# Early-head attention outputs: half-sums joined on ACT and DVE before one store to DRAM, with the prologue pacing of the attention loop retuned

A Trainium2 kernel in Tile, reviewed for correctness before it was run.

## The reference

~~~python
import math
import jax, jax.numpy as jnp
from jax import lax
import numpy as np
D_MODEL = 1024
BATCH = 1
SEQ = 1024
DEPTH = 2
DEC_BATCH = 8
DEC_SEQ = 1
PAST_LEN = 1024
PAGE_SIZE = 128
N_MIXERS = 2
N_A = (DEPTH + 1) // 2
N_B = DEPTH // 2
D_RNN = D_MODEL
LRU_BLOCKS = 4
LRU_BW = D_RNN // LRU_BLOCKS
LRU_C = 8.0
CONV_W = 4
N_HEADS = 16
N_KV = 4
GROUP = N_HEADS // N_KV
HEAD_DIM = 64
Q_DIM = N_HEADS * HEAD_DIM
KV_DIM = N_KV * HEAD_DIM
QKV_DIM = Q_DIM + 2 * KV_DIM
WINDOW = 128
BLOCK = WINDOW
D_FF = 4 * D_MODEL
RMS_EPS = 1e-6
NEG_INF = -1e30
kernel_name = "hybrid_rglru_swa_sink_decoder_step"
def rms_norm(x, g):
    xf = x.astype(jnp.float32)
    y = xf * lax.rsqrt(jnp.mean(xf * xf, axis=-1, keepdims=True) + RMS_EPS)
    return (y * g.astype(jnp.float32)).astype(x.dtype)
def causal_conv(x, prev, w, b):
    t = x.shape[1]
    xp = jnp.concatenate([prev.astype(x.dtype), x], axis=1)
    y = xp[:, 0:t] * w[0]
    for k in range(1, CONV_W):
        y = y + xp[:, k:k + t] * w[k]
    return y + b, xp[:, t:]
def rg_lru(x, h0, w_a, b_a, w_x, b_x, lam):
    n, t, _ = x.shape
    f32 = jnp.float32
    xf = x.astype(f32)
    xb = xf.reshape(n, t, LRU_BLOCKS, LRU_BW)
    r = jax.nn.sigmoid(jnp.einsum('ntkb,kbc->ntkc', xb, w_a.astype(f32)).reshape(n, t, D_RNN) + b_a.astype(f32))
    i = jax.nn.sigmoid(jnp.einsum('ntkb,kbc->ntkc', xb, w_x.astype(f32)).reshape(n, t, D_RNN) + b_x.astype(f32))
    log_a = -LRU_C * r * jax.nn.softplus(-lam.astype(f32))
    a = jnp.exp(log_a)
    u = jnp.sqrt(-jnp.expm1(2.0 * log_a)) * (i * xf)
    def step(h, au):
        a_t, u_t = au
        h = a_t * h + u_t
        return h, h
    h_last, hs = lax.scan(step, h0.astype(f32), (a.swapaxes(0, 1), u.swapaxes(0, 1)))
    return hs.swapaxes(0, 1).astype(x.dtype), h_last.astype(h0.dtype)
def recurrent_block(x, h0, conv_prev, w_in, conv_w, conv_b, w_a, b_a, w_x, b_x, lam, w_out):
    u = x @ w_in
    gate, xr = jnp.split(u, 2, axis=-1)
    xc, conv_new = causal_conv(xr, conv_prev, conv_w, conv_b)
    y, h_new = rg_lru(xc, h0, w_a, b_a, w_x, b_x, lam)
    return (y * jax.nn.gelu(gate)) @ w_out, h_new, conv_new
def qkv_heads(x, w_qkv, q_g, k_g):
    n, t, _ = x.shape
    q, k, v = jnp.split(x @ w_qkv, [Q_DIM, Q_DIM + KV_DIM], axis=-1)
    q = rms_norm(q.reshape(n, t, N_KV, GROUP, HEAD_DIM), q_g)
    k = rms_norm(k.reshape(n, t, N_KV, HEAD_DIM), k_g)
    v = v.reshape(n, t, N_KV, HEAD_DIM)
    return q, k, v
def alibi_slopes():
    h = jnp.arange(1, N_HEADS + 1, dtype=jnp.float32)
    return jnp.exp2(-8.0 * h / N_HEADS).reshape(N_KV, GROUP)
def sink_attention(q, k, v, dist, mask, sinks):
    s = jnp.einsum('...qkgd,...skd->...kgqs', q, k).astype(jnp.float32) * (HEAD_DIM ** -0.5)
    s = s - alibi_slopes()[:, :, None, None] * dist.astype(jnp.float32)
    s = jnp.where(mask, s, NEG_INF)
    sink = sinks.astype(jnp.float32).reshape(N_KV, GROUP)[:, :, None, None]
    m = jnp.maximum(jnp.max(s, axis=-1, keepdims=True), sink)
    e = jnp.exp(s - m)
    p = e / (jnp.sum(e, axis=-1, keepdims=True) + jnp.exp(sink - m))
    return jnp.einsum('...kgqs,...skd->...qkgd', p.astype(v.dtype), v)
def swa_prompt(x, w_qkv, q_g, k_g, sinks, w_out, w_buf):
    n, t, _ = x.shape
    nb = t // BLOCK
    q, k, v = qkv_heads(x, w_qkv, q_g, k_g)
    qb = q.reshape(n, nb, BLOCK, N_KV, GROUP, HEAD_DIM)
    def with_prev(z):
        zb = z.reshape(n, nb, BLOCK, N_KV, HEAD_DIM)
        prev = jnp.pad(zb, ((0, 0), (1, 0), (0, 0), (0, 0), (0, 0)))[:, :-1]
        return jnp.concatenate([prev, zb], axis=2)
    qi = jnp.arange(BLOCK)[:, None]
    si = jnp.arange(2 * BLOCK)[None, :]
    dist = qi + BLOCK - si
    key_pos = jnp.arange(nb)[:, None, None] * BLOCK + si[None] - BLOCK
    mask = (dist >= 0) & (dist < WINDOW) & (key_pos >= 0)
    o = sink_attention(qb, with_prev(k), with_prev(v), dist, mask[:, None, None], sinks)
    y = o.reshape(n, t, Q_DIM) @ w_out
    return y, k[:, t - w_buf:], v[:, t - w_buf:]
def swa_sample(x, k_cache, v_cache, w_qkv, q_g, k_g, sinks, w_out):
    n, s, _ = x.shape
    w_buf = k_cache.shape[1]
    q, k, v = qkv_heads(x, w_qkv, q_g, k_g)
    k_all = jnp.concatenate([k_cache.astype(k.dtype), k], axis=1)
    v_all = jnp.concatenate([v_cache.astype(v.dtype), v], axis=1)
    q_pos = PAST_LEN + jnp.arange(s)
    k_pos = jnp.concatenate([PAST_LEN - w_buf + jnp.arange(w_buf), q_pos])
    dist = q_pos[:, None] - k_pos[None, :]
    mask = (dist >= 0) & (dist < WINDOW)
    o = sink_attention(q, k_all, v_all, dist, mask, sinks)
    y = o.reshape(n, s, Q_DIM) @ w_out
    return y, k_all[:, s:], v_all[:, s:]
def sq_relu_mlp(x, w_up, w_down):
    return jnp.square(jax.nn.relu(x @ w_up)) @ w_down
def setup_inputs(seed: int = 0) -> dict:
    key = jax.random.key(seed)
    ks = jax.random.split(key, 24)
    f32 = jnp.float32
    w_buf = min(WINDOW, PAST_LEN)
    def nrm(k, shape, scale):
        return jax.random.normal(k, shape, f32) * scale
    u = jax.random.uniform(ks[15], (N_A, D_RNN), f32, minval=0.9, maxval=0.999)
    a_base = u ** (1.0 / LRU_C)
    lam = jnp.log(a_base) - jnp.log1p(-a_base)
    return {
        "x_prompt": nrm(ks[0], (BATCH, SEQ, D_MODEL), 1.0),
        "x_sample": nrm(ks[1], (DEC_BATCH, DEC_SEQ, D_MODEL), 1.0),
        "state_rglru_h": nrm(ks[2], (N_A, DEC_BATCH, D_RNN), 0.5),
        "state_rglru_conv": nrm(ks[3], (N_A, DEC_BATCH, CONV_W - 1, D_RNN), 1.0),
        "cache_swa_k": nrm(ks[4], (N_B, DEC_BATCH, w_buf, N_KV, HEAD_DIM), 1.0),
        "cache_swa_v": nrm(ks[5], (N_B, DEC_BATCH, w_buf, N_KV, HEAD_DIM), 1.0),
        "norm_mix_g": 1.0 + nrm(ks[6], (DEPTH, D_MODEL), 0.02),
        "norm_mlp_g": 1.0 + nrm(ks[7], (DEPTH, D_MODEL), 0.02),
        "lru_w_in": nrm(ks[8], (N_A, D_MODEL, 2 * D_RNN), D_MODEL ** -0.5),
        "lru_conv_w": nrm(ks[9], (N_A, CONV_W, D_RNN), CONV_W ** -0.5),
        "lru_conv_b": nrm(ks[10], (N_A, D_RNN), 0.01),
        "lru_w_a": nrm(ks[11], (N_A, LRU_BLOCKS, LRU_BW, LRU_BW), LRU_BW ** -0.5),
        "lru_b_a": nrm(ks[12], (N_A, D_RNN), 0.01),
        "lru_w_x": nrm(ks[13], (N_A, LRU_BLOCKS, LRU_BW, LRU_BW), LRU_BW ** -0.5),
        "lru_b_x": nrm(ks[14], (N_A, D_RNN), 0.01),
        "lru_lambda": lam,
        "lru_w_out": nrm(ks[16], (N_A, D_RNN, D_MODEL), D_RNN ** -0.5),
        "attn_w_qkv": nrm(ks[17], (N_B, D_MODEL, QKV_DIM), D_MODEL ** -0.5),
        "attn_q_norm": 1.0 + nrm(ks[18], (N_B, HEAD_DIM), 0.02),
        "attn_k_norm": 1.0 + nrm(ks[19], (N_B, HEAD_DIM), 0.02),
        "attn_sinks": nrm(ks[20], (N_B, N_HEADS), 0.5),
        "attn_w_out": nrm(ks[21], (N_B, Q_DIM, D_MODEL), Q_DIM ** -0.5),
        "mlp_w_up": nrm(ks[22], (DEPTH, D_MODEL, D_FF), D_MODEL ** -0.5),
        "mlp_w_down": nrm(ks[23], (DEPTH, D_FF, D_MODEL), 0.7 * D_FF ** -0.5),
    }
def reference(x_prompt, x_sample, state_rglru_h, state_rglru_conv, cache_swa_k, cache_swa_v,
              norm_mix_g, norm_mlp_g,
              lru_w_in, lru_conv_w, lru_conv_b, lru_w_a, lru_b_a, lru_w_x, lru_b_x, lru_lambda, lru_w_out,
              attn_w_qkv, attn_q_norm, attn_k_norm, attn_sinks, attn_w_out,
              mlp_w_up, mlp_w_down):
    n_p = x_prompt.shape[0]
    w_buf = cache_swa_k.shape[2]
    yp, ys = x_prompt, x_sample
    h_p_list, c_p_list, k_p_list, v_p_list = [], [], [], []
    h_s_list, c_s_list, k_s_list, v_s_list = [], [], [], []
    for layer in range(DEPTH):
        j = layer // N_MIXERS
        hp = rms_norm(yp, norm_mix_g[layer])
        hs = rms_norm(ys, norm_mix_g[layer])
        if layer % N_MIXERS == 0:
            params = (lru_w_in[j], lru_conv_w[j], lru_conv_b[j], lru_w_a[j], lru_b_a[j],
                      lru_w_x[j], lru_b_x[j], lru_lambda[j], lru_w_out[j])
            h0 = jnp.zeros((n_p, D_RNN), state_rglru_h.dtype)
            c0 = jnp.zeros((n_p, CONV_W - 1, D_RNN), hp.dtype)
            mp, h_p, c_p = recurrent_block(hp, h0, c0, *params)
            ms, h_s, c_s = recurrent_block(hs, state_rglru_h[j], state_rglru_conv[j], *params)
            h_p_list.append(h_p); c_p_list.append(c_p)
            h_s_list.append(h_s); c_s_list.append(c_s)
        else:
            mp, k_p, v_p = swa_prompt(hp, attn_w_qkv[j], attn_q_norm[j], attn_k_norm[j],
                                      attn_sinks[j], attn_w_out[j], w_buf)
            ms, k_s, v_s = swa_sample(hs, cache_swa_k[j], cache_swa_v[j], attn_w_qkv[j], attn_q_norm[j],
                                      attn_k_norm[j], attn_sinks[j], attn_w_out[j])
            k_p_list.append(k_p); v_p_list.append(v_p)
            k_s_list.append(k_s); v_s_list.append(v_s)
        yp = yp + mp
        ys = ys + ms
        yp = yp + sq_relu_mlp(rms_norm(yp, norm_mlp_g[layer]), mlp_w_up[layer], mlp_w_down[layer])
        ys = ys + sq_relu_mlp(rms_norm(ys, norm_mlp_g[layer]), mlp_w_up[layer], mlp_w_down[layer])
    return (yp, ys,
            jnp.stack(h_p_list), jnp.stack(c_p_list), jnp.stack(k_p_list), jnp.stack(v_p_list),
            jnp.stack(h_s_list), jnp.stack(c_s_list), jnp.stack(k_s_list), jnp.stack(v_s_list))
_drawn_inputs = setup_inputs
def setup_inputs(seed=0):
    import zlib
    import numpy as np
    out = dict(_drawn_inputs(seed))
    spreads = {}
    factors = {'norm_mlp_g': 2.911,
     'lru_b_a': 25.613,
     'lru_b_x': 8.0,
     'attn_q_norm': 45.392,
     'attn_k_norm': 7.856,
     'attn_sinks': 200.0}
    for name, (base, spread) in spreads.items():
        noise = np.random.default_rng([zlib.crc32(name.encode()), seed]).standard_normal(out[name].shape)
        drawn = base * np.exp(spread * noise) if base else spread * noise
        out[name] = __import__('jax').numpy.asarray(drawn.astype(out[name].dtype))
    for name, factor in factors.items():
        out[name] = (out[name] * factor).astype(out[name].dtype)
    return out
~~~

## The kernel before

This version passed the check below.

Parts that the change does not touch are left out, as marked.

~~~python
import math
from contextlib import ExitStack
import numpy as np
import concourse.bass as bass
import concourse.tile as tile
from concourse import mybir
from concourse._compat import with_exitstack
F32 = mybir.dt.float32
F32R = mybir.dt.float32r
AF = mybir.ActivationFunctionType
ALU = mybir.AluOpType
PSUM = bass.MemoryType.PSUM
P = 128
D = 1024
M8 = D // P
SEQ = 1024
NS = 8
T = SEQ + NS
CH = T // 3
NCH = 3
DFF = 4096
NB = SEQ // P
HALF = T // 2
NCK = 5
NSP = [14, 15]
CHUNKS = [[range(3 * c, min(3 * c + 3, 14)) for c in range(NCK)],
          [[14, 0, 1]] + [range(3 * c - 1, 3 * c + 2) for c in range(1, NCK)]]
KEPT = [None, 14]
RQ = 2 * P * 3
QT = T // 4
KCOLS = [slice(c * CH, (c + 1) * CH) for c in range(NCH)]
QCOLS = [slice(0, 3 * P), slice(3 * P, 6 * P), slice(6 * P, T)]
NPAIR = DFF // (2 * P)
EPS = 1e-6
MASKED = 256.0 * 1e30
SLOPES = [2.0 ** (-8.0 * (h + 1) / 16.0) for h in range(16)]
HEAD_PERM = [((2 * (t // 4) + u) * 4 + t % 4) for t in range(8) for u in range(2)]
VEC = {}
# ... lines 39 to 47 left out
NVEC = _off
C_DIST, C_ID, C_BLK = 0, 256, 384
NCONST = 512
LRU = [(s[0], int(s[1])) for s in (
    "c1 c0 x4 g0 c2 c3 r0 c4 x5 s0 g1 c5 r1 x7 x6 s1 g2 r2 s2 c7 o5 c6 o0 o1 o3 g3 r3 s3 o6 o2 o4 o7").split()]
@with_exitstack
def trunk(ctx: ExitStack, tc: tile.TileContext, I, O):
    nc = tc.nc
    pe, act, dve, pool, sp = nc.tensor, nc.scalar, nc.vector, nc.gpsimd, nc.sync
    cp = ctx.enter_context(tc.tile_pool(name="cp", bufs=1))
    ap = ctx.enter_context(tc.tile_pool(name="ap", bufs=33))
    wp = ctx.enter_context(tc.tile_pool(name="wp", bufs=12))
    rp = ctx.enter_context(tc.tile_pool(name="rp", bufs=2))
# ... lines 61 to 65 left out
    def swap_banks(name):
        open_banks.close()
        psum["pool"] = open_banks.enter_context(tc.tile_pool(name=name, bufs=8, space=PSUM, reuse_waits="tile"))
    swap_banks("p0")
    def swap_small(name, bufs, width=CH):
# ... lines 71 to 73 left out
        small["pool"] = open_small.enter_context(tc.tile_pool(name=name, bufs=bufs, reuse_waits="tile"))
# ... lines 75 to 79 left out
    def A(s="a"):
        return ap.tile([P, T], F32, tag="A", name=nm(s))
    def W(s="w"):
        return wp.tile([P, T], F32, tag="W", name=nm(s))
    def S(s="s", n=CH):
        t = small["pool"].tile([P, small["width"]], F32, tag="S", name=nm(s))
        return t if n == small["width"] else t[:, :n]
    BANKS = {"N": 1, "P": 3, "S": 2, "T": 1, "O": 1}
    ring = ["P", "P", "P", "S", "S", "T", "O"]
    turn = [0]
    def B(tag=None):
# ... lines 91 to 93 left out
        return psum["pool"].tile([P, 512], F32, tag=tag, bufs=BANKS[tag], name=nm("b" + tag))
    def DB(tag):
        return psum["pool"].tile([P, 1024], F32, tag="D" + tag, bufs=2 if tag == "G" else 1, name=nm("bD"))
# ... lines 97 to 104 left out
    con = cp.tile([P, NCONST], F32, name="con")
    ones = cp.tile([P, P], F32, name="ones")
    pool.memset(ones, 1.0 / D)
    vec = cp.tile([P, NVEC], F32, name="vec")
    aux = cp.tile([P, CH], F32, name="aux")
# ... lines 110 to 121 left out
    def fetch(n):
        while len(raws) < min(n, len(units)):
# ... lines 124 to 127 left out
            if not direct:
                raws.append(small["pool"].tile([P, RQ], F32, tag="Q", name=nm("raw")))
            elif name[:2] == "ds" and j >= 2:
                raws.append(A("raw"))
            else:
                raws.append(rp.tile([P, D], F32, tag="R", name=nm("raw")))
# ... lines 134 to 257 left out
    def token_factors(ssq, out=None):
        ps = B("N")[:, :CH]
        with tc.high_priority():
            ssq.total(ps)
            return rstd_m2(ps, out)
    def norm_chunk(ssq, xs, gname, hs, c, engs=(dve, dve)):
        r = token_factors(ssq)
        for m in range(M8):
# ... lines 266 to 268 left out
    def pin_tables():
        tc.keep_in_program_order(act.preload_act_table_set("natural_log_exp_and_others"))
    def down_steps(w, srcs, xs, gname, hs, before=None, after=None, col=lambda m, k: k * P, early=0):
        for c in range(NCH):
            ssq = SumSq() if gname else None
# ... lines 274 to 290 left out
            if gname:
                norm_chunk(ssq, xs, gname, hs, c)
    def entry_steps(w, srcs, xs, gname, r, spill, before, after, early=(), grow=None):
        stats = []
        for c in range(NCH):
# ... lines 296 to 353 left out
    class TokenOps:
# ... lines 355 to 357 left out
        def make(self, name, js=range(4)):
            for j in js:
                self.ops[name].append(getattr(self, name)(*self.pairs[j], j))
        def early(self, m):
            j = m // 2
            if m < 4:
# ... lines 364 to 379 left out
        def T2(self, e, o, j):
            dve.tensor_tensor(e[:, H1], o[:, H1], e[:, H0], ALU.subtract)
            return op_of(e[:, H1], A, HALF)
        def T1(self, e, o, j):
            return op_of(e[:, H0], A if j else W, HALF)
        def T4(self, e, o, j):
            dve.tensor_tensor(o[:, H0], o[:, H0], e[:, H1], ALU.subtract)
            return op_of(o[:, H0], A, HALF)
    BY = {1: ("A11", "B11"), 2: ("A12", "B21"), 3: ("S4", "B22"), 4: ("A22", "T4"),
          5: ("S1", "T1"), 6: ("S2", "T2"), 7: ("S3", "T3")}
    LOOK = 4
    ORDER = (1, 2, 6, 7, 5, 4, 3)
    FINAL = (1, 2, 6, 7, 5, 3, 4)
    LASTS = (("up", NPAIR - 1), ("dn", 4 * NCK - 1))
    SOON = (8, 9, 10, 11, 12, 13, 15)
    PROG = [("up", q, i) for q in (0, 1) for i in (1, 2)] + [("up", q, i) for i in (3, 7, 6, 5, 4) for q in (0, 1)]
    PROG += [("up", q, i) for q in range(2, NPAIR) for i in (FINAL if ("up", q) in LASTS else ORDER)]
    NUP = len(PROG)
    PROG += [("dn", b, i) for b in range(4 * NCK) for i in (FINAL if ("dn", b) in LASTS else ORDER)]
    SUMS = {"S1": ("A21", "A22", ALU.add), "S2": ("S1", "A11", ALU.subtract),
# ... lines 400 to 469 left out
    PLACE = {n: slice(k * HALF, (k + 1) * HALF) for k, n in enumerate(("B11", "T3", "B21", "B22", "T1", "T2", "T4"))}
# ... lines 471 to 488 left out
    def sums_of(e, o, to):
        t = small["pool"].tile([P, T], F32, tag="U", name=nm("ts"))
# ... lines 491 to 503 left out
    def sums_kept(e, o, ops):
        t = small["pool"].tile([P, T], F32, tag="U", name=nm("ts"))
# ... lines 506 to 523 left out
    def mlp_products(layer, tok, pw, r, spill, acc, gnext, after):
# ... lines 525 to 534 left out
        for n, (kind, q, i) in enumerate(PROG):
# ... lines 536 to 555 left out
            d = z["g"] if i in (1, 5, 6) else z[7] if i == 4 else z.get(i, z["g"])
            with ExitStack() as s:
                if final and i != 1:
                    s.enter_context(tc.issue_after(last["product"]))
                last["product"] = product(d, alone, wt, (tok if up else ahead).ops[x] if up else ahead.ops[q // 4][x])
            e, o, g = z["e"], z["o"], inner(z["g"])
            e0, e1, o0, o1 = [quarters(t[:, h]) for t in (e, o) for h in (H0, H1)]
            if i in (1, 6, 5) or i == 3:
                t, f = {1: (e0, g), 6: (o0, g), 5: (o1, g), 3: (e1, inner(d))}[i]
                with tc.high_priority():
                    last["copy"] = act.copy(t, f).ins
            if i == 2:
                dve.tensor_tensor(e0, inner(d), e0, ALU.add)
# ... lines 569 to 581 left out
            elif ready:
                m, t = 2 * (q % 4) + (ready == "o"), z[ready]
                if q < 4 * NCK - 4:
                    pool.dma_start(acc[m], t, accum_op=ALU.add)
                else:
                    pool.dma_start(t, acc[m], accum_op=ALU.add)
                    xs[m] = t
            if i == (4 if 3 in z else 3):
# ... lines 590 to 597 left out
            if up and q == NPAIR - 1:
                k = ORDER.index(i)
                ahead.fetch(0, (3 if KEPT[layer] is None else 2) * (k + 1), n)
                ahead.split(n)
            elif not up:
                c, k = q // 4, 7 * (q % 4) + ORDER.index(i)
                ahead.split(n)
                if c + 1 < NCK:
                    ahead.fetch(c + 1, 8 * k // 20 if k <= 20 else 8 + 3 * (k - 20), n)
                else:
                    if k < rest:
                        raw.append(last_tile(k))
                    if k in (11, 15, 19, 23) and raw:
                        with tc.issue_after(last["copy"]):
                            hs.append(op_at(*raw.pop(0)))
        swap_banks(f"pd{layer}")
        swap_small(f"s{layer + 1}", *((9,) if layer else (8, QCOLS[0].stop)))
        ws = [unit(f"ds{layer}", j, min(2, rest - 1 - j)) for j in range(rest)]
        hn = [(A("hh"), A("hl")) for _ in range(M8)] if gnext else None
        run(down_steps(lambda m: ws, hs, xs, gnext, hn, after=after, col=lambda m, k: m * P))
        return hn
    def attention(hs):
        qg = cp.tile([P, 1], F32, name="qg")
        kg = cp.tile([P, 1], F32, name="kg")
        nsink = cp.tile([P, 16], F32, name="nsink")
        nsink_row = cp.tile([P, 1], F32, name="nsink_row")
# ... lines 624 to 631 left out
        den = [cp.tile([P, 4], F32, name=f"den{i}") for i in range(4)]
        fac = [cp.tile([P, 4 * NB], F32, name=f"fac{i}") for i in range(4)]
        fq = cp.tile([P, 2 * NB], F32, name="fq")
        halves = blk[:, 0:P:P // 2]
        def take_out(o):
            s, x = S("sq"), S("x")
            act.activation(s, o, AF.Square)
            act.copy(x, o)
            return s, x
        def qk_norm(sx, gcol):
# ... lines 642 to 648 left out
        qs = {}
        lower, upper = slice(0, P // 2), slice(P // 2, P)
        def parts(x):
            hi = S("hi")
            act.copy(r_(hi), x)
            dve.tensor_tensor(r_(x), x, hi, ALU.subtract)
            return hi, x
# ... lines 656 to 662 left out
        def q_take(t, c, ps):
# ... lines 664 to 672 left out
            if c == 2:
                for u in range(2):
                    h = slice(64 * u, 64 * u + 64)
                    dve.tensor_copy(qblk[h, :, p, u, i], ps[h, SEQ - sl.start:T - sl.start])
            for u, (own, other) in enumerate(((lower, upper), (upper, lower))):
                sp.dma_start(qs[t][u][own, sl], hi[own, :])
                sp.dma_start(qs[t][u][other, sl], lo[own, :])
            return s
        stq = {}
        def q_stats(t, c, s):
# ... lines 683 to 686 left out
            for b in (6, 7, 0, 1, 2, 3, 4, 5):
                r, j = divmod(b, 4)
                with ExitStack() as x:
                    if chain:
                        x.enter_context(tc.issue_after(chain))
                    chain = pe.matmul(st[32 * j:32 * j + 32, r * P:r * P + P], lhsT=blk[:, 0:P:4], rhs=ss[b // 3][:, b % 3 * P:b % 3 * P + P],
                                      start=True, stop=True).ins
            sb = S("sts", 256)
            act.copy(sb, st[:, 0:256])
            def rest():
                for r in range(2):
# ... lines 698 to 712 left out
        def k_evac(p, c, sx):
# ... lines 714 to 716 left out
            if c == 2:
                o = 2 * CH
                kout = S("kout")
                pool.tensor_copy(kout[:, :P], k[:, SEQ - P - o:SEQ - o])
                sp.dma_start(O["k"][p], kout[:, :P])
                pool.tensor_copy(ks[:, p, :], k[:, SEQ - o:T - o])
            for n, x in enumerate(parts(k)):
                for u, own in enumerate((lower, upper)):
                    for half in (lower, upper):
                        sp.dma_start(kst[p][u][n][half, cs(c)], x[own, :])
        done = set()
        def proj_steps(tag, w, cols, take, evac):
            ps = [B("P")[:, :sl.stop - sl.start] for sl in cols]
            for k in range(M8):
                if k == 2 and late:
                    late.pop()()
                for a, (wt, xt) in enumerate(passes(w, hs[k])):
                    for c, sl in enumerate(cols):
                        pe.matmul(ps[c], lhsT=r_(wt[:, k * P:k * P + P]), rhs=r_(xt[:, sl]),
                                  start=(k == 0 and a == 0), stop=(k == M8 - 1 and a == 2))
                    yield
            sx = [take(c, o) for c, o in enumerate(ps)]
            yield
            for c in range(NCH):
                evac(c, sx[c])
                yield
        v_tiles = [(W("vh"), W("vl")) for _ in range(2)]
        vnew = tc.dram_tile([2, D], F32, name="vnew")
        def vblk(b, p):
            return [x[:, b * P:b * P + P] for x in v_tiles[p]]
        def v_proj():
            w = [unit("v", 0, 1), unit("v", 1, 1)]
            def mms(o, sl):
                n = 0
                for k in range(M8):
                    wh, wl = w[k // 4]
                    xh, xl = hs[k]
                    ws = slice((k % 4) * 256, (k % 4) * 256 + 256)
                    for xt, wt in ((xh, wh), (xh, wl), (xl, wh)):
                        pe.matmul(o, lhsT=r_(xt[:, sl]), rhs=r_(wt[:, ws]), start=(n == 0), stop=(n == 3 * M8 - 1))
                        n += 1
            for b2 in range(NB // 2):
                ps = B("S")
                for j in range(2):
                    b = 2 * b2 + j
                    mms(ps[:, j * 256:j * 256 + 256], slice(b * P, b * P + P))
                for p in range(2):
                    v = ps.rearrange("p (b q d) -> p b q d", b=2, q=2)[:, :, p, :]
                    if p:
                        hi, lo = [x[:, 2 * b2 * P:2 * b2 * P + 2 * P].rearrange("p (b d) -> p b d", b=2) for x in v_tiles[p]]
                    else:
                        x = v_tiles[0][b2 // 2][:, b2 % 2 * 512:b2 % 2 * 512 + 512].rearrange("p (b a d) -> p b a d", b=2, a=4)
                        hi, lo = x[:, :, 0:4:3, :], x[:, :, 1:3, :]
                        v = v.rearrange("p b (u d) -> p b u d", u=2)
                    act.copy(r_(hi), v)
                    dve.tensor_tensor(r_(lo), v, hi, ALU.subtract)
                if b2 > 1:
                    stats0.pop()()
                if b2 == 3:
                    vo = S("vo")
                    act.copy(vo[:, :256], ps[:, 256:512])
                    sp.dma_start(O["v"], vo[:, :256])
            ps = B("T")
            mms(ps[:NS, :256], slice(SEQ, T))
            vo = S("vo")
            act.copy(vo[:NS, :256], ps[:NS, :256])
            sp.dma_start(vnew.rearrange("h (n j) -> (h n) j", n=4), vo[:NS, :256])
        bias2 = A("bias")
        ses = [W("se"), W("se")]
        ses = [x[:, h * 514:h * 514 + 514].rearrange("p (u k) -> p u k", u=2) for x in ses for h in range(2)]
        outs = {}
        ohl = {}
        halfsums = [tc.dram_tile([P, 2, 2, SEQ], F32, name=f"hs{q}") for q in range(2)]
        srcs = [None] * M8
        STEPS = [(t + i, b) for t in (0, 2) for b in range(NB) for i in range(2)] + [(t, b) for t in range(4, 8) for b in range(NB)]
        WAVE = [(k, m) for k in (0, 1, 4, 2) for m in range(3)] + [(0, 3)]
        WAVE += [(5, 0), (5, 1), (5, 2), (1, 3), (3, 0), (3, 1), (3, 2), (4, 3), (2, 3), (5, 3), (3, 3)] + [(6, m) for m in range(4)]
        osm = aux[:, 2 * P:2 * P + 8 * NS].rearrange("p (t n) -> p t n", t=8)
        live = {}
        def heads(t):
            p, i = divmod(t, 4)
            return [(2 * p + u) * 4 + i for u in range(2)]
        def stage_a(j):
            t, b = STEPS[j]
            p, i = divmod(t, 4)
            se, dn, s = ses[j % 4], den[j % 4], B("S")
            hd = heads(t)
            k0 = max(b - 1, 0) * P
            n = P if b == 0 else 2 * P
            f = fac[t % 4]
            for u in range(2):
                o = (j % 2) * 512 + u * 256
                pool.tensor_scalar(bias2[:, o + 256 - n:o + 256], distM[:, 256 - n:256], f[:, 2 * NB + 2 * b + u:2 * NB + 2 * b + u + 1],
                                   0.25 * SLOPES[hd[u]], ALU.mult, ALU.mult)
            pool.tensor_copy(se[:, :, 256], nsink[:, hd[0]:hd[1] + 1:4])
            for u in range(2):
                for a, y in enumerate(kst[p][u]):
                    pe.matmul(s[:, u * 256:u * 256 + 256], lhsT=r_(qs[t][u][:, b * P:b * P + P]), rhs=r_(y[:, k0:k0 + 256]),
                              start=(a == 0), stop=(a == 1))
            for u in range(2):
                o = (j % 2) * 512 + u * 256 + 256
                dve.tensor_tensor_reduce(
                    se[:, u, 256 - n:256], s[:, u * 256:u * 256 + n], bias2[:, o - n:o],
                    scale=f[:, 2 * b + u:2 * b + u + 1], scalar=nsink[:, hd[u]:hd[u] + 1], op0=ALU.add, op1=ALU.min, accum_out=dn[:, u:u + 1])
                last["exp"] = act.activation(se[:, u, 256 - n:257], se[:, u, 256 - n:257], AF.Exp, scale=-1.0,
                                             bias=dn[:, u:u + 1], accum_out=dn[:, 2 + u:3 + u]).ins
            last["recip"] = dve.reciprocal(dn[:, 2:4], dn[:, 2:4]).ins
            for u in range(2):
                e = se[:, u, 256 - n:256]
                last["norm"] = pool.tensor_scalar(e, e, dn[:, 2 + u:3 + u], 0.0, ALU.mult, ALU.add).ins
        def stage_b(j):
            t, b = STEPS[j]
            se, pt = ses[j % 4], B("T")
            first = 1 if b == 0 else 0
            for h in range(first, 2):
                for u in range(2):
                    pe.transpose(pt[:, h * 256 + u * P:h * 256 + u * P + P], se[:, u, h * P:h * P + P], ident)
            if t < 4:
                if t % 2 == 0:
                    live["pair"] = (W("pt"), W("pt"))
                hi, lo = [x[:, 0:1024].rearrange("p (x i q) -> p x i q", x=4, i=2)[:, 2 * first:4, t % 2, :] for x in live["pair"]]
                src = pt.rearrange("p (x q) -> p x q", x=4)[:, 2 * first:4, :]
                act.copy(r_(hi), src)
                dve.tensor_tensor(r_(lo), src, hi, ALU.subtract)
                return
            pw = W("pt")
            hi, lo = pw[:, 0:512], pw[:, 512:1024]
            d = slice(256 * first, 512)
            act.copy(r_(hi[:, d]), pt[:, d])
            dve.tensor_tensor(r_(lo[:, d]), pt[:, d], hi[:, d], ALU.subtract)
            live["pt", j] = (hi, lo)
        def stage_pair(j):
            t, b = STEPS[j]
            op, pair = B("O"), live.pop("pair")
            first = 1 if b == 0 else 0
            for u in range(2):
                n = 0
                for h in range(first, 2):
                    k = b - 1 + h
                    v = v_tiles[0][k // 4][:, k % 4 * 256 + u * P:k % 4 * 256 + u * P + P]
                    for y in pair:
                        pe.matmul(op[:, u * 256:u * 256 + 256], lhsT=r_(v), rhs=r_(y[:, h * 512 + u * 256:h * 512 + u * 256 + 256]),
                                  start=(n == 0), stop=(n == 3 - 2 * first))
                        n += 1
            for u in range(2):
                s = ob[:, (b % 2 * 2 + u) * 256:(b % 2 * 2 + u) * 256 + 256]
                (dve.tensor_copy if u else act.copy)(s, op[:, u * 256:u * 256 + 256])
            s = ob[:, b % 2 * 512:b % 2 * 512 + 512]
            sp.dma_start(halfsums[t // 2][:, :, :, b * P:b * P + P], s.rearrange("p (u i q) -> p u i q", u=2, i=2))
        def fetch_o(t):
            srcs[t] = ohl[t] = (A("oh"), A("ol"))
            for u, own in enumerate((lower, upper)):
                sp.dma_start(ohl[t][1][own, 0:SEQ], halfsums[t // 2][own, u, t % 2, :])
        def add_o(q):
            with tc.issue_after(last["norm"]):
                for u, (own, other) in enumerate(((lower, upper), (upper, lower))):
                    pool.dma_start(halfsums[q][own, u], halfsums[q][other, u], accum_op=ALU.add)
        def stage_c(j):
            t, b = STEPS[j]
            p = t // 4
            if b == 0 and t < 6:
                outs[t] = A("o")
            elif b == 0:
                srcs[t] = ohl[t] = (A("oh"), A("ol"))
            if b % 2 == 0:
                live["o"] = B("O")
            op = live["o"]
            hi, lo = live.pop(("pt", j))
            first = 1 if b == 0 else 0
            o = op[:, (b % 2) * 256:(b % 2) * 256 + 256]
            n = 0
            for h in range(first, 2):
                vh, vl = vblk(b - 1 + h, p)
                d = slice(h * 256, h * 256 + 256)
                for x, y in ((vh, hi), (vh, lo), (vl, hi)):
                    pe.matmul(o, lhsT=r_(x), rhs=r_(y[:, d]), start=(n == 0), stop=(n == 3 * (2 - first) - 1))
                    n += 1
            if b % 2 == 1:
                dst = slice((b - 1) * P, (b + 1) * P)
                for u in range(2):
                    h = slice(64 * u, 64 * u + 64)
                    src = op[h, :].rearrange("p (b u q) -> p b u q", b=2, u=2)[:, :, u, :]
                    d = [x[h, dst].rearrange("p (b q) -> p b q", b=2) for x in ((outs[t],) if t < 6 else ohl[t])]
                    if t < 6:
                        (dve.tensor_copy if u else act.copy)(d[0], src)
                    else:
                        last["o"] = act.copy(r_(d[0]), src).ins
                        dve.tensor_tensor(r_(d[1]), src, d[0], ALU.subtract)
        kc, vc, zs = [], [], []
        def load_cache():
            z = S("z")
            sp.dma_start(z[:, 129:257], I["dist_s"])
            zs.append(z)
            for p in range(2):
                kt = A("kc")
                kv = kt[:, :D].rearrange("p (n j) -> p n j", n=NS)
                sp.dma_start(kv[:, :, 0:127], I["k_cache"][p])
                dve.tensor_copy(kv[:, :, 127], ks[:, p, :])
                sp.dma_start(O["ks"][p], kt[:, :D])
                kc.append(kv)
            for h in range(2):
                vt = A("vc")
                vv = vt[:, :D].rearrange("p (n j) -> p n j", n=4)
                for part in (slice(0, 112), slice(112, 127)):
                    sp.dma_start(vv[part], I["v_cache"][part, 4 * h:4 * h + 4, :])
                sp.dma_start(vt[127:128, :D], vnew[h:h + 1, :])
                sp.dma_start(O["vs"][h], vt[:, :D])
                vc.append(vv)
        def samples():
# ... lines 926 to 929 left out
            dd = cp.tile([P, 5], F32, name="dd")
# ... lines 931 to 969 left out
            for t in range(8):
                p, i = divmod(t, 4)
                for u in range(2):
                    h = slice(64 * u, 64 * u + 64)
                    dve.tensor_copy(osm[h, t, :], sv[h, :, p, u, i])
        with tc.issue_after(last["copy"]):
            wk, wq = unit("k", 0, 1), unit("q", 0, 1)
        proj_many([wk, wq], hs, lambda i, c, o: q_evac(0, c, o) if i else k_evac(0, c, take_out(o)), (KCOLS, QCOLS))
        v_proj()
        def filler():
            for t in range(1, 8):
                if t == 4:
                    yield from proj_steps(("k", 1), unit("k", 1, 1), KCOLS, lambda c, o: take_out(o), lambda *a: k_evac(1, *a))
                yield from proj_steps(("q", t), unit("q", t, 1 if t < 7 else 0), QCOLS, lambda *a, t=t: q_take(t, *a),
                                      lambda *a, t=t: q_stats(t, *a))
            late.pop()()
        def split_o(t, sl):
            if t < 4:
                hi, lo = [x[:, sl] for x in ohl[t]]
                with tc.issue_after(last["exp"]), tc.issue_after(last["recip"]):
                    act.copy(r_(hi), lo)
                    dve.tensor_tensor(r_(lo), lo, hi, ALU.subtract)
                return
            if t not in ohl:
                srcs[t] = ohl[t] = (A("oh"), A("ol"))
            split_act_dve(ohl[t][0], ohl[t][1], outs[t][:, sl], sl)
        def between(m, c):
            if c < 0 or (m, c) == (4, 0):
                need(m + 1, False)
            if m > 4 and c == 0:
                need(min(m + 2, M8))
            if (m, c) == (6, 0):
                load_cache()
            if (m, c) == (0, 1):
                side.append(samples())
            if (m, c) == (0, 2):
                for t in range(8):
                    split_act_dve(ohl[t][0], ohl[t][1], osm[:, t, :], slice(SEQ, T))
        side = []
        fill = filler()
        def take(n):
            for _ in range(n):
                next(fill, None)
        NJ = 8 * NB
        WHEN = (44, 47, 49, 54, 60)
        FETCH, SPLIT = (33, 34, 41, 46), (49, 52, 46, 50)
        CHUNK = (cs(0), cs(1), slice(2 * CH, SEQ))
        ADD = (22, 36)
        AHEAD, T0, T1, TF, J0 = 2, 32, 5, 3.6, 52
        ob = A("ob")
        take(T0)
        for j in range(AHEAD):
            stage_a(j)
            take(T1)
        for j in range(NJ):
            if j + AHEAD < NJ:
                while ("q", STEPS[j + AHEAD][0]) not in done:
                    take(1)
                stage_a(j + AHEAD)
            if j == J0:
                run(fill)
                xs, need, grow, fill = out_proj("wo1", srcs, spill, "g_mlp1", None, spill1, before=between, after=ahead(1), early=WAVE)
            if j in FETCH:
                fetch_o(FETCH.index(j))
            if j in ADD:
                add_o(ADD.index(j))
            if 37 <= j < 43:
                split_o((j + 1) % 2, CHUNK[(j - 37) // 2])
            if j in SPLIT:
                split_o(SPLIT.index(j) + 2, cs(0))
            if j in WHEN:
                ensure(index["wo1", WHEN.index(j)])
            if j == J0 + 5:
                grow(2)
            if J0 + 4 <= j < J0 + 6:
                split_o(j - J0 - 2, slice(CH, SEQ))
            n = int((j + 1) * TF) - int(j * TF) if j < J0 else 3 if j < J0 + 8 else 4
            if j < 32 and j % 2:
                stage_b(j)
                take(n)
                continue
            take(n // 2)
            if 0 < j <= 32:
                stage_pair(j - 2)
            stage_b(j)
            if j < J0 + 8:
                take(n - n // 2)
            stage_c(j - 1) if j > 32 else None
            if j >= J0 + 8:
                take(n - n // 2)
        take(4)
        stage_c(NJ - 1)
        for t in range(4, 6):
            with tc.issue_after(last["o"]):
                split_o(t, slice(CH, SEQ))
        more = True
        while more:
            with ExitStack() as s:
                if "smp" in last:
                    s.enter_context(tc.issue_after(last["smp"]))
                more = next(fill, fill) is not fill
            with tc.issue_after(last["mm"]):
                for s in side:
                    next(s, None)
# ... lines 1074 to 1081 left out
    def queue(eng, op, *a, **kw):
        with ExitStack() as s:
            if eng in order:
                s.enter_context(tc.issue_after(order[eng]))
            order[eng] = op(*a, **kw).ins
    def put_x(eng, ms, c):
        for m in ms:
            queue(eng, eng.dma_start, xs[m][:, cs(c)], I["xT"][m][:, cs(c)])
    def put_w(q):
        queue(sp, sp.dma_start, raws[q // 2][:, 512 * (q % 2):512 * (q % 2) + 512], I["w_first"][q])
    put_x(act, (1, 2, 3), 0)
    put_x(sp, (0,), 0)
    put_w(0)
    put_w(1)
    put_x(sp, (4,), 0)
    put_w(2)
    put_w(3)
    with tc.issue_after(order[sp]):
        fetch(4)
    for c in (1, 2):
        put_x(sp, range(M8), c)
    order.pop(act)
    pin_tables()
    act.copy(r_(ones), ones)
    hs = [(A("hh"), A("hl")) for _ in range(M8)]
    gw = 4 * M8
    dve.tensor_scalar(vec[:, :gw], vec[:, :gw], -0.5, None, ALU.mult)
    sp8 = cp.tile([P, M8], F32, name="sp8")
    nsp8 = cp.tile([P, M8], F32, name="nsp8")
# ... lines 1111 to 1116 left out
    dve.reciprocal(with_z, with_z)
    with tc.issue_after(order[pool]):
        pool.tensor_tensor(with_z, with_z, with_e, ALU.mult)
    pool.tensor_tensor(with_e, with_z, with_z, ALU.mult)
# ... lines 1121 to 1130 left out
    def tokens(c, ms):
        for m in ms:
            x, (hi, lo), g = xs[m][:, cs(c)], hs[m], V("g_mix0", m)
            queue(act, act.activation, r_(hi[:, cs(c)]), x, AF.Copy, scale=g)
            queue(dve, dve.scalar_tensor_tensor, r_(lo[:, cs(c)]), x, g, hi[:, cs(c)], ALU.mult, ALU.subtract)
    def squares(c):
        ssq = SumSq()
        with tc.issue_after(order[act]), tc.issue_after(order[dve]):
            for m in range(M8):
                sq, add = ssq.add(xs[m][:, cs(c)], m)
                order[act], order[dve] = sq, add or order[dve]
        return ssq
    def factor(ssq, c):
        with tc.issue_after(last["mm"]):
            token_factors(ssq, rx[:, cs(c)])
    queue(sp, sp.dma_start, con, I["con"])
    cst = cp.tile([P, M8, 3, NS], F32, name="cst")
    pre = aux[:, 2 * P:2 * P + M8 * NS].rearrange("p (m n) -> p m n", m=M8)
    tap = S("tap")[:, :M8 * NS].rearrange("p (m n) -> p m n", m=M8)
    queue(sp, sp.dma_start, cst, I["conv_state"])
    h0 = cp.tile([P, M8, NS], F32, name="h0")
    queue(sp, sp.dma_start, h0, I["h_state"])
    sp.dma_start(O["conv"][:, :, 3:19].rearrange("p m (k n) -> p m k n", k=2), cst[:, :, 1:3, :])
    for k in range(3):
        wk = VV(f"cw{k}").unsqueeze(2).broadcast_to([P, M8, NS])
# ... lines 1156 to 1161 left out
    IN_W = (2, 3, 5, 6, 7)
    def conv_evac(m, c, o):
        if c == 0:
            xrc[m] = (A("xr"), (W if m in IN_W else A)("xc"))
        xr, xc = xrc[m]
        with tc.high_priority():
            last["xr", m] = dve.tensor_tensor(xr[:, cs(c)], o, rx[:, cs(c)], ALU.mult).ins
        act.activation(xc[:, cs(c)], xr[:, cs(c)], AF.Identity, scale=V("cw3", m), bias=V("cb", m))
    def conv(m):
        xr, xc = xrc.pop(m)
        with tc.issue_after(last["xr", m if m < 6 else 6]):
            for d, w in ((1, "cw2"), (2, "cw1"), (3, "cw0")):
                dve.scalar_tensor_tensor(xc[:, d:SEQ], xr[:, 0:SEQ - d], V(w, m), xc[:, d:SEQ], ALU.mult, ALU.add)
            dve.tensor_tensor(xc[:, SEQ:T], xc[:, SEQ:T], pre[:, m, :], ALU.add)
        pool.dma_start(O["conv"][:, m, 19:27], xr[:, SEQ:T])
        pool.dma_start(O["conv"][:, m, 0:3], xr[:, SEQ - 3:SEQ])
        hi, lo = A("xch"), A("xcl")
        split_act_dve(hi, lo, xc, slice(0, T))
        xcs[m] = (hi, lo)
        ys[m] = xc
    def xr_stage(m):
        for c, o in proj(unit("in", 8 + m, 3), hs):
            conv_evac(m, c, o)
    def xr_first():
# ... lines 1186 to 1191 left out
        for q in range(4):
            tokens(0, (2 * q,))
            sl = slice(512 * (q % 2), 512 * (q % 2) + 512)
            hi, lo = wf[q // 2]
            queue(act, act.copy, r_(hi[:, sl]), raws[q // 2][:, sl])
            queue(dve, dve.tensor_tensor, r_(lo[:, sl]), raws[q // 2][:, sl], hi[:, sl], ALU.subtract)
            tokens(0, (2 * q + 1,))
            for k in (2 * q, 2 * q + 1):
                for u in range(2):
                    mm_group([pair[u]], first, hs, [0], ks=(k,), col=at[u])
        with tc.issue_after(order[act]), tc.issue_after(order[dve]):
            ws += [unit("in", 8 + m, 3 - m) for m in (2, 3)]
        tokens(1, range(M8))
# ... lines 1205 to 1210 left out
        def group(m, c, ssq=None):
            o = B()[:, :CH]
            for k, _ in enumerate(mm_steps([o], ws[m], hs, [c], **({"col": at[m]} if m < 2 else {}))):
                if k == 3 and ssq:
                    ready[0] += 1
# ... lines 1216 to 1218 left out
            flush()
        with tc.issue_after(last["mm"]):
            group(2, 0)
        group(3, 0)
# ... lines 1223 to 1235 left out
    def gates(kb):
        w = unit("gate", kb, 3)
        xk = [xcs.pop(2 * kb), xcs.pop(2 * kb + 1)]
        for mm in range(2):
            for g, b in ((1, "bx"), (0, "ba")):
                ri = A("ri")
                for c, o in proj(w, xk, col=lambda k: k * 512 + g * 256 + mm * P):
                    with tc.high_priority():
                        last["gate"] = act.activation(ri[:, cs(c)], o, AF.Sigmoid, bias=V(b, 2 * kb + mm)).ins
                if g:
                    dve.tensor_tensor(ri, ri, ys[2 * kb + mm], ALU.mult)
                rr[2 * kb + mm, g] = ri
    def recur(kb):
        ms = (2 * kb, 2 * kb + 1)
        for m in ms:
            act.activation(ys[m], rr[m, 0], AF.Tanh, scale=sp8[:, m:m + 1])
        with tc.issue_after(last["gate"]):
            for m in ms:
                act.activation(rr[m, 0], rr[m, 0], AF.Exp, scale=nsp8[:, m:m + 1])
# ... lines 1255 to 1262 left out
    def scans(kb):
        for m in (2 * kb, 2 * kb + 1):
            r, i, t = rr.pop((m, 0)), rr.pop((m, 1)), ys[m]
            with tc.issue_after(last["xr", 6 if kb else 5]):
                dve.tensor_tensor(i, t, i, ALU.mult)
            dve.tensor_tensor_scan(t[:, :SEQ], r[:, :SEQ], i[:, :SEQ], 0.0, ALU.mult, ALU.add)
            pool.tensor_tensor(t[:, SEQ:T], r[:, SEQ:T], h0[:, m, :], ALU.mult)
            pool.tensor_tensor(t[:, SEQ:T], t[:, SEQ:T], i[:, SEQ:T], ALU.add)
            pool.dma_start(O["h"][:, m, :], t[:, SEQ - 1:T])
    gos = {}
    def gate_out(m):
        y = ys.pop(m)
        for c, o in proj(unit("in", m, 3 if ("o", m) != LRU[-1] else 0), hs):
            g = S("g")
            dve.tensor_tensor(g, o, rx[:, cs(c)], ALU.mult)
            act.activation(g, g, AF.Gelu_apprx_tanh)
            dve.tensor_tensor(y[:, cs(c)], y[:, cs(c)], g, ALU.mult)
        hi, lo = A("goh"), A("gol")
        split_act_dve(hi, lo, y, slice(0, T))
        gos[m] = (hi, lo)
    stages = {"x": xr_stage, "c": conv, "g": gates, "r": recur, "s": scans, "o": gate_out}
# ... lines 1284 to 1311 left out
_OUT_SHAPES = {
# ... lines 1313 to 1347 left out
def _layout(a):
# ... lines 1349 to 1379 left out
    put("qg", np.tile(f("attn_q_norm")[0], 2)[:, None])
    put("kg", np.tile(f("attn_k_norm")[0], 2)[:, None])
# ... lines 1382 to 1395 left out
def _build(arrays):
    import concourse.bacc as bacc
    nc = bacc.Bacc("TRN2", target_bir_lowering=False, num_devices=1)
    I = {n: nc.dram_tensor(n, a.shape, mybir.dt.from_np(a.dtype), kind="ExternalInput").ap() for n, a in arrays.items()}
    O = {n: nc.dram_tensor("o_" + n, s, F32, kind="ExternalOutput").ap() for n, s in _OUT_SHAPES.items()}
# ... lines 1401 to 1424 left out
~~~

## The change

For heads t < 4 the value product leaves the high-part and low-part results on opposite partition halves of one PSUM bank. The change adds the two halves on chip: ACT copies the bank to SBUF, and DVE adds the PSUM half to the opposite SBUF half. The finished output then goes to a DRAM tile half the old size, so the later accumulate DMAs and the split fetch disappear. The prologue counts `T0` and `T1` are retuned so that the first attention step is issued earlier among the projection steps.

~~~diff
--- before.py
+++ after.py
@@ -785,9 +785,9 @@
         ses = [W("se"), W("se")]
         ses = [x[:, h * 514:h * 514 + 514].rearrange("p (u k) -> p u k", u=2) for x in ses for h in range(2)]
         outs = {}
         ohl = {}
-        halfsums = [tc.dram_tile([P, 2, 2, SEQ], F32, name=f"hs{q}") for q in range(2)]
+        early = [tc.dram_tile([P, 2, SEQ], F32, name=f"ho{q}") for q in range(2)]
         srcs = [None] * M8
         STEPS = [(t + i, b) for t in (0, 2) for b in range(NB) for i in range(2)] + [(t, b) for t in range(4, 8) for b in range(NB)]
         WAVE = [(k, m) for k in (0, 1, 4, 2) for m in range(3)] + [(0, 3)]
         WAVE += [(5, 0), (5, 1), (5, 2), (1, 3), (3, 0), (3, 1), (3, 2), (4, 3), (2, 3), (5, 3), (3, 3)] + [(6, m) for m in range(4)]
@@ -857,21 +857,18 @@
                     for y in pair:
                         pe.matmul(op[:, u * 256:u * 256 + 256], lhsT=r_(v), rhs=r_(y[:, h * 512 + u * 256:h * 512 + u * 256 + 256]),
                                   start=(n == 0), stop=(n == 3 - 2 * first))
                         n += 1
-            for u in range(2):
-                s = ob[:, (b % 2 * 2 + u) * 256:(b % 2 * 2 + u) * 256 + 256]
-                (dve.tensor_copy if u else act.copy)(s, op[:, u * 256:u * 256 + 256])
-            s = ob[:, b % 2 * 512:b % 2 * 512 + 512]
-            sp.dma_start(halfsums[t // 2][:, :, :, b * P:b * P + P], s.rearrange("p (u i q) -> p u i q", u=2, i=2))
+            s = ob[:, b % 4 * 256:b % 4 * 256 + 256]
+            z = oz[:, b % 2 * 512:b % 2 * 512 + 512]
+            act.copy(z, op)
+            for u, (own, other) in enumerate(((lower, upper), (upper, lower))):
+                x = slice(u * 256, u * 256 + 256)
+                dve.tensor_tensor(s[own, :], op[own, x], z[other, x], ALU.add)
+            sp.dma_start(early[t // 2][:, :, b * P:b * P + P], s.rearrange("p (i q) -> p i q", i=2))
         def fetch_o(t):
             srcs[t] = ohl[t] = (A("oh"), A("ol"))
-            for u, own in enumerate((lower, upper)):
-                sp.dma_start(ohl[t][1][own, 0:SEQ], halfsums[t // 2][own, u, t % 2, :])
-        def add_o(q):
-            with tc.issue_after(last["norm"]):
-                for u, (own, other) in enumerate(((lower, upper), (upper, lower))):
-                    pool.dma_start(halfsums[q][own, u], halfsums[q][other, u], accum_op=ALU.add)
+            sp.dma_start(ohl[t][1][:, 0:SEQ], early[t // 2][:, t % 2, :])
         def stage_c(j):
             t, b = STEPS[j]
             p = t // 4
             if b == 0 and t < 6:
@@ -1013,11 +1010,10 @@
         NJ = 8 * NB
         WHEN = (44, 47, 49, 54, 60)
         FETCH, SPLIT = (33, 34, 41, 46), (49, 52, 46, 50)
         CHUNK = (cs(0), cs(1), slice(2 * CH, SEQ))
-        ADD = (22, 36)
-        AHEAD, T0, T1, TF, J0 = 2, 32, 5, 3.6, 52
-        ob = A("ob")
+        AHEAD, T0, T1, TF, J0 = 2, 25, 8, 3.6, 52
+        ob, oz = A("ob"), A("oz")
         take(T0)
         for j in range(AHEAD):
             stage_a(j)
             take(T1)
@@ -1030,10 +1026,8 @@
                 run(fill)
                 xs, need, grow, fill = out_proj("wo1", srcs, spill, "g_mlp1", None, spill1, before=between, after=ahead(1), early=WAVE)
             if j in FETCH:
                 fetch_o(FETCH.index(j))
-            if j in ADD:
-                add_o(ADD.index(j))
             if 37 <= j < 43:
                 split_o((j + 1) % 2, CHUNK[(j - 37) // 2])
             if j in SPLIT:
                 split_o(SPLIT.index(j) + 2, cs(0))
~~~

## The check

The check is the build for the chip, then a run in the instruction-level simulator with its race detector on. The run must end, and the outputs must be finite and agree with the reference within bounds. The ways it can end:

A. it passes
B. a data race: two accesses to the same memory (SBUF, PSUM or DRAM) that nothing orders, a PSUM bank conflict among them
C. a semaphore race: a wait that different increments can meet, or an increment or clear that is not ordered with a wait and can change what the wait sees
D. deadlock or hang: instructions wait on each other for ever, whether the build finds the cycle, the simulator stops, or the run times out
E. NaN or inf turns up in an output or on the way
F. wrong values: finite, but they differ from the reference by more than the check allows
G. a read of memory that was never written or still holds another tile's data, or an access out of bounds
H. the build refuses the kernel: no space, an operand or instruction that the hardware rules do not allow, or a check of the builder such as low-precision accumulation
I. the chip stops the program with an error

## The review, before the run

**Layout of the new sum: safe.** `v_tiles[0]` stores groups as hi0, lo0, lo1, hi1 (`x[:, :, 0:4:3, :]` and `x[:, :, 1:3, :]`). In columns u=0 the high part is therefore on partitions 0–63, and in columns u=1 on 64–127. `op[own, x]` plus `z[other, x]` is the same sum the accumulate DMA formed. Columns are (u, i, q), so `s.rearrange("p (i q) -> p i q", i=2)` matches `early[t // 2][:, t % 2, :]`.

**Operand rules: safe.** Each add has one PSUM input and one SBUF input. The Trainium skill's "VectorE: DVE Perf Modes" page says the refusal over start partitions compares SBUF inputs only. The "PSUM" page allows one PSUM tensor input. Start partitions are 0 and 64.

**PSUM bank `O`: safe.** ACT reads `op`, and DVE reads it only after `z` is written. Tile orders same-bank accesses, and all 512 columns are written before the copy.

**`ob` and `oz`: safe.** Four slots of 256 and two of 512 both end at 1024, within T = 1032. Reuse at b+4 and b+2 is through tracked tiles.

**DRAM `early`: safe.** Eight writes per tile cover all of SEQ. The last pair is issued at j=32, and the first fetch is at j=33. Tile tracks the dependency.

**Slots of tag A: tight.** Around j=27 the visible count is 16 `hs`, 1 bias, 2 `ob`/`oz`, 8 `kst`, 4 for q2 and q3, and 2 for q4. That is 33 of 33, if `kst` and `qs` come from A. One over would probably only wait, because stage_a(28..31) does not need q4.

**Prologue pacing: least trusted.** One `proj_steps` run yields 8·3 = 24 times in the matmuls, once after `take`, and three times in the evacuations, so 28 in all. Filler steps 1–28 are q1, and q2 begins at step 29.

`q_stats` needs all three chunks (`ss[b // 3]`), so it completes at step 28. It leaves its tail in `rest()`, where the transposed factors must be formed after the `sb` copy. The visible place that runs a deferred tail is `if k == 2 and late: late.pop()()`, plus one pop at the end of the filler. In q2, k=2 begins at its 7th step, which is global step 35.

`STEPS[1]` is (1, 0), so `stage_a(1)` reads `fac[1]` three ways:
- the pool bias product reads `f[:, 2 * NB + 2 * b + u ...]`;
- the DVE reduce takes `scale=f[:, 2 * b + u ...]`;
- through those two, the exponentials depend on it.

| | steps before stage_a(0) | steps before stage_a(1) | q1 tail runs at |
|---|---|---|---|
| before | 32 | 32 + 5 = 37 | 35 |
| after | 25 | 25 + 8 = 33 | 35 |

After the change the read of `fac[1]` is traced two steps before its only first write. The guard `while ("q", STEPS[j + AHEAD][0]) not in done` sits in the main loop only and does not cover the two prologue calls. Tile takes dependencies from program order, so it would see a read followed by a write and would not put the write first. `fac1` is a fresh `cp` tile; no earlier writer is visible.

`qs[1]` itself is safe, since `q_take` runs at step 25. For t=0, the two `stats0.pop()()` calls in `v_proj` most likely finish its factors before the filler. Later heads keep their margins: q4 is needed at 41 + 108 = 149 and its tail runs at 147; q5 at 177 against 175.

What could save this version is an unseen branch in the omitted lines after `rest()` that runs the q1 tail at once. The unconditional `late.pop()()` at the end of the filler makes the deferred path look general.

**Numerics: safe.** The fp32 add replaces an fp32 accumulate of the same two terms.

If it fails, the first symptom should be a read of unwritten `fac1`. It could instead surface as NaN, or as a build stop over a tile with no slot.

Chances: A 29, B 3, C 1, D 6, E 9, F 4, G 42, H 5, I 1.

Forecast: G

## The result

The version read memory that it had not written, or went out of bounds.

~~~text
RuntimeError: Attempt to read data for sbuf tensor fac1_11358 (id: 1057) accessed memory that's uninitialized
~~~

## The repair

A later version passed the same check. Against the failing version:

~~~diff
--- before.py
+++ after.py
@@ -1009,18 +1009,20 @@
                 next(fill, None)
         NJ = 8 * NB
         WHEN = (44, 47, 49, 54, 60)
         FETCH, SPLIT = (33, 34, 41, 46), (49, 52, 46, 50)
         CHUNK = (cs(0), cs(1), slice(2 * CH, SEQ))
         AHEAD, T0, T1, TF, J0 = 2, 25, 8, 3.6, 52
         ob, oz = A("ob"), A("oz")
         take(T0)
         for j in range(AHEAD):
+            while ("q", STEPS[j][0]) not in done:
+                take(1)
             stage_a(j)
             take(T1)
         for j in range(NJ):
             if j + AHEAD < NJ:
                 while ("q", STEPS[j + AHEAD][0]) not in done:
                     take(1)
                 stage_a(j + AHEAD)
             if j == J0:
                 run(fill)
~~~

## Why

The tool names `fac1`, the tile made by `fac = [cp.tile([P, 4 * NB], F32, name=f"fac{i}") for i in range(4)]`. `stage_a` reads it through `f = fac[t % 4]`. The first step that needs `fac[1]` is `STEPS[1]`, which is (1, 0), so the reader is `stage_a(1)` in the prologue.

The filler runs the projection of head pair 1 first. One `proj_steps` run yields 8 · 3 = 24 times in the products, once after `take`, and three times in the evacuations. That makes 28 steps.

`q_take` runs at step 25, and the third `q_stats` at step 28. `q_stats` leaves a tail, `rest()`, and the next printed place in the filler that runs deferred work is `if k == 2 and late: late.pop()()`. In the next projection that point is its 7th step, so global step 35.

The passing version ran `take(32)`, then `stage_a(0)`, then `take(5)`, so `stage_a(1)` was emitted after step 37. The tail had already been emitted at 35.

With `T0, T1 = 25, 8`, `stage_a(0)` comes after step 25 and `stage_a(1)` after step 33. The tail is then still two steps away. The `pool.tensor_scalar` for `bias2` and the `dve.tensor_tensor_reduce` with `scale=f[...]` are both emitted before the first write of `fac1`.

Tile orders accesses by the order in which the code emits them. A read emitted first makes the later write wait for the read, not the other way round. The simulator therefore reaches a read of bytes that nothing has written.

In the main loop the line `while ("q", STEPS[j + AHEAD][0]) not in done:` prevents this. The first two calls of `stage_a` stand outside that loop, and `stage_a(1)` had only the counts to protect it.

The repair adds the same test to the prologue: `while ("q", STEPS[j][0]) not in done:` with `take(1)`, before `stage_a(j)`. By the count above it should draw two more steps before `stage_a(1)`; that number is inferred. The effect is that the write is emitted before the read, and Tile then makes the read wait. This cures the fault and does not merely quiet the checker. `T0, T1 = 25, 8` stay as they were, so the prologue no longer relies on those counts for the readiness that `done` records.

The rest of the change had no part in the fault. The on-chip addition with `oz`, the `early` DRAM tiles, the single-DMA `fetch_o` and the removal of `add_o` all stand unaltered in the version that passed.

Three things are not settled. The message does not say whether the pool product or the DVE reduce made the refused read. The body of `rest()` and the line that adds to `done` are not printed, so that the tail writes `fac` is inferred from the counts, the named tile and the repair. No run shows the old counts together with the new on-chip sum; by the arithmetic that pairing would not read `fac1` early (not run).

## On a chip

Yes: nothing would make the read wait for the write, so head pair 1 in block 0 would take its bias and score scale from whatever bytes SBUF held there, most likely giving wrong attention output with no error. This rests on the code's emission order; nothing shown says what those bytes would hold, and no chip run is shown.

## The review in hindsight

The review forecast the right letter, tile and reader. The step that decided it was the table that set the step before `stage_a(1)` (37 before, 33 after) against the step of the deferred tail (35). Noting that the `done` guard "does not cover the two prologue calls" closed the one way out visible in the print, and the repair adds that guard there, indexed by `STEPS[j]`.

It also separated `qs[1]`, which is written at step 25 and so is ready in time, from `fac[1]`, which is not. Stopping at the projection's own evacuation would have made step 28 look early enough.

One small flaw: it announces three reads of `fac[1]` and lists two direct ones, the third being only their consequence. The large chance left for a pass rested on an early run of the tail in omitted lines, which could not be ruled out from the print; the result rules it out.

## What to carry to other kernels

When a change retunes how many steps of a generator run before a consumer, count the step at which each value the consumer reads is written, deferred tails included, and compare it with the new count. A readiness test inside the main loop does not protect prologue calls of the same stage. Under Tile a read emitted ahead of its write is not a dependency on that write, so a pacing constant that decides emission order can decide correctness as well as speed.
